# HGRN2 intra-chunk attention: assembling the level products into one score matrix per head, with a fused key and query scaling instruction

A Trainium2 kernel in raw Bass, reviewed for correctness before it was run.

## The reference

~~~python
import jax, jax.numpy as jnp
from jax import lax
import numpy as np
D_MODEL = 1024
BATCH = 1
SEQ = 512
DEPTH = 2
N_MIXERS = 2
NORM_EPS = 1e-6
MLA_HEADS = 8
MLA_Q_LORA = 384
MLA_KV_LORA = 256
MLA_NOPE = 128
MLA_ROPE = 64
MLA_V = 128
ROPE_THETA = 10000.0
ATTN_QBLOCK = 128
HG_HEADS = 8
HG_DK = D_MODEL // HG_HEADS
HG_DV = D_MODEL // HG_HEADS
HG_CHUNK = 64
PEER_HEADS = 8
PEER_NKEYS = 128
PEER_EXPERTS = PEER_NKEYS * PEER_NKEYS
PEER_QDIM = 256
PEER_HALF = PEER_QDIM // 2
PEER_TOPK = 16
PEER_TBLOCK = 128
kernel_name = 'hybrid_mla_hgrn2_peer'
def _rmsnorm(x, g):
    xf = x.astype(jnp.float32)
    y = xf * lax.rsqrt(jnp.mean(xf * xf, axis=-1, keepdims=True) + NORM_EPS)
    return (y * g.astype(jnp.float32)).astype(x.dtype)
def _rope_tables(positions):
    inv = ROPE_THETA ** (-jnp.arange(0, MLA_ROPE, 2, dtype=jnp.float32) / MLA_ROPE)
    ang = positions.astype(jnp.float32)[..., None] * inv
    return jnp.cos(ang), jnp.sin(ang)
def _rope(x, cos, sin):
    x1, x2 = jnp.split(x.astype(jnp.float32), 2, axis=-1)
    return jnp.concatenate([x1 * cos - x2 * sin, x2 * cos + x1 * sin], axis=-1).astype(x.dtype)
def _mla(h, cos, sin, w_in, q_norm, w_q_up, kv_norm, w_kv_up, w_out):
    B, S, _ = h.shape
    z = h @ w_in
    c_q = z[..., :MLA_Q_LORA]
    c_kv = z[..., MLA_Q_LORA:MLA_Q_LORA + MLA_KV_LORA]
    k_rope = _rope(z[..., MLA_Q_LORA + MLA_KV_LORA:], cos, sin)
    q = (_rmsnorm(c_q, q_norm) @ w_q_up).reshape(B, S, MLA_HEADS, MLA_NOPE + MLA_ROPE)
    q_nope = q[..., :MLA_NOPE]
    q_rope = _rope(q[..., MLA_NOPE:], cos[:, :, None], sin[:, :, None])
    kv = (_rmsnorm(c_kv, kv_norm) @ w_kv_up).reshape(B, S, MLA_HEADS, MLA_NOPE + MLA_V)
    k_nope = kv[..., :MLA_NOPE]
    v = kv[..., MLA_NOPE:]
    scale = (MLA_NOPE + MLA_ROPE) ** -0.5
    nb = S // ATTN_QBLOCK
    qn_b = (q_nope * scale).reshape(B, nb, ATTN_QBLOCK, MLA_HEADS, MLA_NOPE).swapaxes(0, 1)
    qr_b = (q_rope * scale).reshape(B, nb, ATTN_QBLOCK, MLA_HEADS, MLA_ROPE).swapaxes(0, 1)
    starts = jnp.arange(nb, dtype=jnp.int32) * ATTN_QBLOCK
    kpos = jnp.arange(S, dtype=jnp.int32)
    def block(args):
        qn, qr, start = args
        s = (jnp.einsum('bqhd,bkhd->bhqk', qn, k_nope)
             + jnp.einsum('bqhr,bkr->bhqk', qr, k_rope)).astype(jnp.float32)
        qpos = start + jnp.arange(ATTN_QBLOCK, dtype=jnp.int32)
        mask = kpos[None, :] <= qpos[:, None]
        s = jnp.where(mask, s, -jnp.inf)
        p = jax.nn.softmax(s, axis=-1).astype(v.dtype)
        return jnp.einsum('bhqk,bkhd->bqhd', p, v)
    o = lax.map(block, (qn_b, qr_b, starts))
    o = o.swapaxes(0, 1).reshape(B, S, MLA_HEADS * MLA_V)
    return o @ w_out
def _hgrn2(h, lb, w_in, out_norm, w_out):
    B, S, _ = h.shape
    F = HG_HEADS * HG_DK
    E = HG_HEADS * HG_DV
    z = h @ w_in
    q_pre = z[..., :F]
    f_pre = z[..., F:2 * F]
    i_in = z[..., 2 * F:2 * F + E]
    g_pre = z[..., 2 * F + E:]
    f = lb + (1.0 - lb) * jax.nn.sigmoid(f_pre.astype(jnp.float32))
    log_f = jnp.log(f)
    k = 1.0 - f
    q = jax.nn.silu(q_pre.astype(jnp.float32))
    v = i_in.astype(jnp.float32)
    nc = S // HG_CHUNK
    def chunks(t, d):
        return t.reshape(B, nc, HG_CHUNK, HG_HEADS, d).transpose(1, 0, 3, 2, 4)
    causal = jnp.tril(jnp.ones((HG_CHUNK, HG_CHUNK), dtype=bool))[:, :, None]
    def step(state, inp):
        qc, kc, vc, lfc = inp
        b = jnp.cumsum(lfc, axis=2)
        o_inter = jnp.einsum('bhtd,bhde->bhte', qc * jnp.exp(b), state)
        diff = b[:, :, :, None, :] - b[:, :, None, :, :]
        decay = jnp.where(causal, jnp.exp(jnp.where(causal, diff, 0.0)), 0.0)
        a = jnp.einsum('bhtd,bhsd,bhtsd->bhts', qc, kc, decay)
        o_intra = jnp.einsum('bhts,bhse->bhte', a, vc)
        b_last = b[:, :, -1:, :]
        state = (jnp.exp(b_last[:, :, 0, :])[..., None] * state
                 + jnp.einsum('bhsd,bhse->bhde', kc * jnp.exp(b_last - b), vc))
        return state, o_inter + o_intra
    state0 = jnp.zeros((B, HG_HEADS, HG_DK, HG_DV), jnp.float32)
    _, o = lax.scan(step, state0, (chunks(q, HG_DK), chunks(k, HG_DK), chunks(v, HG_DV), chunks(log_f, HG_DK)))
    o = o.transpose(1, 0, 3, 2, 4).reshape(B, S, HG_HEADS, HG_DV)
    o = o * lax.rsqrt(jnp.mean(o * o, axis=-1, keepdims=True) + NORM_EPS)
    o = o.reshape(B, S, E) * out_norm.astype(jnp.float32) * jax.nn.silu(g_pre.astype(jnp.float32))
    return o.astype(h.dtype) @ w_out
def _peer(h, w_q, sub_keys, u, v):
    B, S, D = h.shape
    xb = h.reshape(B * S // PEER_TBLOCK, PEER_TBLOCK, D)
    def block(xt):
        q = (xt @ w_q).reshape(PEER_TBLOCK, PEER_HEADS, 2, PEER_HALF)
        s = jnp.einsum('thpd,hpnd->thpn', q, sub_keys).astype(jnp.float32)
        s1, i1 = lax.top_k(s[:, :, 0], PEER_TOPK)
        s2, i2 = lax.top_k(s[:, :, 1], PEER_TOPK)
        cand = (s1[..., :, None] + s2[..., None, :]).reshape(PEER_TBLOCK, PEER_HEADS, PEER_TOPK * PEER_TOPK)
        cidx = (i1[..., :, None] * PEER_NKEYS + i2[..., None, :]).reshape(PEER_TBLOCK, PEER_HEADS, PEER_TOPK * PEER_TOPK)
        top, pos = lax.top_k(cand, PEER_TOPK)
        eidx = jnp.take_along_axis(cidx, pos, axis=-1)
        gates = jax.nn.softmax(top, axis=-1)
        act = jax.nn.gelu(jnp.einsum('td,thkd->thk', xt, u[eidx]).astype(jnp.float32), approximate=False)
        return jnp.einsum('thk,thkd->td', (gates * act).astype(xt.dtype), v[eidx])
    return lax.map(block, xb).reshape(B, S, D)
def setup_inputs(seed: int = 0) -> dict:
    key = jax.random.key(seed)
    ks = jax.random.split(key, 20)
    n_a = (DEPTH + N_MIXERS - 1) // N_MIXERS
    n_b = DEPTH // N_MIXERS
    F = HG_HEADS * HG_DK
    E = HG_HEADS * HG_DV
    def nrm(k, shape, scale):
        return jax.random.normal(k, shape, jnp.float32) * scale
    def gain(k, shape):
        return 1.0 + 0.02 * jax.random.normal(k, shape, jnp.float32)
    return {
        'x': nrm(ks[0], (BATCH, SEQ, D_MODEL), 1.0),
        'positions': jnp.broadcast_to(jnp.arange(SEQ, dtype=jnp.int32), (BATCH, SEQ)),
        'ln_mix': gain(ks[1], (DEPTH, D_MODEL)),
        'ln_ffn': gain(ks[2], (DEPTH, D_MODEL)),
        'ln_final': gain(ks[3], (D_MODEL,)),
        'mla_w_in': nrm(ks[4], (n_a, D_MODEL, MLA_Q_LORA + MLA_KV_LORA + MLA_ROPE), D_MODEL ** -0.5),
        'mla_q_norm': gain(ks[5], (n_a, MLA_Q_LORA)),
        'mla_w_q_up': nrm(ks[6], (n_a, MLA_Q_LORA, MLA_HEADS * (MLA_NOPE + MLA_ROPE)), MLA_Q_LORA ** -0.5),
        'mla_kv_norm': gain(ks[7], (n_a, MLA_KV_LORA)),
        'mla_w_kv_up': nrm(ks[8], (n_a, MLA_KV_LORA, MLA_HEADS * (MLA_NOPE + MLA_V)), MLA_KV_LORA ** -0.5),
        'mla_w_out': nrm(ks[9], (n_a, MLA_HEADS * MLA_V, D_MODEL), (MLA_HEADS * MLA_V) ** -0.5),
        'hg_w_in': nrm(ks[10], (n_b, D_MODEL, 2 * F + 2 * E), D_MODEL ** -0.5),
        'hg_lb': nrm(ks[11], (DEPTH, F), 0.5),
        'hg_out_norm': gain(ks[12], (n_b, E)),
        'hg_w_out': nrm(ks[13], (n_b, E, D_MODEL), E ** -0.5),
        'peer_w_q': nrm(ks[14], (DEPTH, D_MODEL, PEER_HEADS * PEER_QDIM), D_MODEL ** -0.5),
        'peer_sub_keys': nrm(ks[15], (DEPTH, PEER_HEADS, 2, PEER_NKEYS, PEER_HALF), PEER_HALF ** -0.5),
        'peer_u': nrm(ks[16], (DEPTH, PEER_EXPERTS, D_MODEL), D_MODEL ** -0.5),
        'peer_v': nrm(ks[17], (DEPTH, PEER_EXPERTS, D_MODEL), (PEER_HEADS * PEER_TOPK) ** -0.5),
    }
def reference(x, positions, ln_mix, ln_ffn, ln_final, mla_w_in, mla_q_norm, mla_w_q_up, mla_kv_norm,
              mla_w_kv_up, mla_w_out, hg_w_in, hg_lb, hg_out_norm, hg_w_out, peer_w_q, peer_sub_keys,
              peer_u, peer_v):
    cos, sin = _rope_tables(positions)
    p = jax.nn.softmax(hg_lb.astype(jnp.float32), axis=0)
    lb_all = jnp.cumsum(p, axis=0) - p[0:1]
    h = x
    for i in range(DEPTH):
        j = i // N_MIXERS
        hn = _rmsnorm(h, ln_mix[i])
        if i % N_MIXERS == 0:
            h = h + _mla(hn, cos, sin, mla_w_in[j], mla_q_norm[j], mla_w_q_up[j], mla_kv_norm[j],
                         mla_w_kv_up[j], mla_w_out[j])
        else:
            h = h + _hgrn2(hn, lb_all[i], hg_w_in[j], hg_out_norm[j], hg_w_out[j])
        h = h + _peer(_rmsnorm(h, ln_ffn[i]), peer_w_q[i], peer_sub_keys[i], peer_u[i], peer_v[i])
    return _rmsnorm(h, ln_final)
_drawn_inputs = setup_inputs
def setup_inputs(seed=0):
    import zlib
    import numpy as np
    out = dict(_drawn_inputs(seed))
    spreads = {}
    factors = {'ln_mix': 3.158,
     'ln_ffn': 41.147,
     'ln_final': 9.027,
     'mla_q_norm': 8.0,
     'mla_kv_norm': 8.0,
     'hg_out_norm': 18.052}
    for name, (base, spread) in spreads.items():
        noise = np.random.default_rng([zlib.crc32(name.encode()), seed]).standard_normal(out[name].shape)
        drawn = base * np.exp(spread * noise) if base else spread * noise
        out[name] = __import__('jax').numpy.asarray(drawn.astype(out[name].dtype))
    for name, factor in factors.items():
        out[name] = (out[name] * factor).astype(out[name].dtype)
    return out
~~~

## The kernel before

This version passed the check below.

Parts that the change does not touch are left out, as marked.

~~~python
from contextlib import ExitStack
import numpy as np
import concourse.bass as bass
from concourse import mybir
ALU = mybir.AluOpType
ACT = mybir.ActivationFunctionType
AX = mybir.AxisListType
F32 = mybir.dt.float32
F32R = mybir.dt.float32r
BF16 = mybir.dt.bfloat16
F16 = mybir.dt.float16
I32 = mybir.dt.int32
U32 = mybir.dt.uint32
P = 128
SEQ, DM = 512, 1024
TT = SEQ // P
KC = DM // P
HEADS = 8
EPS = 1e-6
Q_LORA, KV_LORA, NOPE, ROPE = 384, 256, 128, 64
QC, VC = Q_LORA // P, KV_LORA // P
ATT_SCALE = float(NOPE + ROPE) ** -0.5
THETA = 10000.0
NKEYS, TOPK = 128, 16
HK = HEADS * TOPK
AHEAD = 3
LEVELS = 7
STAIRS = 8 * TOPK + 8
LOWEST = -3.0e38
SMALLEST_F = 2.0 ** -63
INV_2PI = 1.0 / (2.0 * np.pi)
ROUNDER = 12582912.0
TWO_PI = [6.28125, 0.0019350051879882812]
TWO_PI.append(2.0 * np.pi - TWO_PI[0] - TWO_PI[1])
PI_BELOW = 3.1415925
RING = 4
GF = 4
GG = NKEYS // GF
DENSE_T = TT - 1
D = DENSE_T * P
FAR = TT - 1
QUADS = D // 4
HALF_QUADS = 8
HALF_TOK = 4 * HALF_QUADS
HALVES = QUADS // HALF_QUADS
ROWS = 6
EARLY_ROWS = 4
FIRST_GATHER = 12
FIRST_DVE_LOW = 28
ROUTES_AT = 32
FIRST_QUAD, END_QUAD = 36, 116
STREAM = [("z", 7), ("q_up", 6), ("k_up", 2), ("v_up", 2), ("mla_out", 8),
# ... lines 53 to 55 left out
BASE, N_TILES = {}, 0
# ... lines 57 to 59 left out
C_ID, C_ONE, C_IOTA, C_CAUSAL, C_INV, C_SGN, C_COLS = 0, 128, 256, 384, 512, 513, 514
G_NAMES = [("mix0", KC), ("ffn0", KC), ("mix1", KC), ("ffn1", KC), ("q", QC), ("kv", VC), ("out", KC),
           ("lb0", KC), ("lb1", KC)]
G_AT, G_COLS = {}, 0
# ... lines 64 to 66 left out
ARENA = 26272
M_LEVEL, M_IOTA, M_PAIR, M_COLS = SEQ, SEQ + 8 * P, SEQ + 9 * P, SEQ + 9 * P + 2 * TOPK
GATE_UNIT = 4096.0
# ... lines 70 to 78 left out
def lows_before(n):
    return sum(not low_by_dve(k) for k in range(n)), sum(low_by_dve(k) for k in range(n))
class Banks:
    def __init__(self):
        self.bank, self.before, self.ready, self.frees = {}, {}, {}, {}
        self.signals = 0
        self.count = {"act": 0, "dve": 0, "exp": 0, "state": 0, "kd": 0, "sum": 0}
        self.turn, self.last = {}, {}
    def add(self, key, frees, tile=None, banks=tuple(range(8))):
        n = self.turn.get(banks, 0)
        self.turn[banks] = n + 1
        bank = self.bank[key] = banks[n % len(banks)]
        self.before[key] = self.last.get(bank)
        self.last[bank] = key
        if tile is None:
            self.signals += 1
            self.ready[key] = ("ps_ready", self.signals)
        else:
            self.ready[key] = ("tile_used", tile + 1)
        self.count[frees] += 1
        self.frees[key] = (frees, self.count[frees])
def recurrence():
    for n in range(8 * HEADS + 2):
        h, p = divmod(n, 8)
        if n < 8 * HEADS:
            if p == 1:
                yield "kd", h, 0
            yield "a", h, p
            if p == 2:
                yield "st", h, 0
        if n >= 2:
            yield ("values", *divmod(n - 2, 8))
            if (n - 2) % 8 == 7:
                yield "ho", (n - 2) // 8, 0
        if n % 8 == 0 and n >= 16:
            yield "hss", n // 8 - 2, 0
    yield "hss", HEADS - 1, 0
def plan():
    b = Banks()
    def norm(k):
        for c in range(KC):
            b.add(("xT", k, c), "dve")
    def eight(name, last_tile, frees):
        for n in range(8):
            b.add((name, n), frees, last_tile if n == 7 else None)
    norm(0)
    for m in range(7):
        if m == 6:
            b.add(("zss", 0), "dve")
            b.add(("zss", 1), "dve")
        b.add(("z", m), "dve" if m >= 5 else "act", BASE["z"] + m)
    for m in range(16):
        end = 3 * m + 2
        b.add(("q_up", m), "act" if m < 8 else "dve", BASE["q_up"] + end // 8 if end % 8 == 7 else None)
    for m in range(8):
        end = 2 * m + 1
        b.add(("k_up", m), "act", BASE["k_up"] + end // 8 if end % 8 == 7 else None)
    eight("v_up", BASE["v_up"] + VC - 1, "act")
    for n in range(4 * HEADS + AHEAD + 1):
        if n < 4 * HEADS:
            b.add(("s", n), "exp", None, (0, 1, 2, 3))
        if AHEAD <= n < 4 * HEADS + AHEAD:
            b.add(("pT", n - AHEAD), "act", None, (4, 5))
        if n > AHEAD and (n - AHEAD) % 4 == 0:
            b.add(("o", (n - AHEAD) // 4 - 1), "dve", None, (6, 7))
    eight("mla_out", BASE["mla_out"] + 7, "dve")
# ... lines 145 to 163 left out
    for what, h, p in recurrence():
        if what == "a":
            b.add(("a", h, p), "dve", None, (0, 1, 2, 3))
        elif what != "values":
            b.add((what, h), *{"kd": ("kd", None, (4,)), "st": ("state", None, (5,)),
                               "ho": ("act", None, (6, 7)), "hss": ("sum", None, (5,))}[what])
    eight("hg_out", BASE["hg_out"] + 7, "dve")
    peer(1)
    return b
def model(nc, x, pos, consts, masks, gains, fgain, frows, mla_t, hg_t, pq_t, keys_t, u_t, u_rows, v_t, out):
    jobs = plan()
    ctx = ExitStack()
    with ctx:
        def sb(name, shape, dt=F32):
            return ctx.enter_context(nc.sbuf_tensor(name, shape, dt))
        sems = {}
        def sem(name):
            if name not in sems:
                sems[name] = ctx.enter_context(nc.semaphore(name))
            return sems[name]
        acts_dram = nc.dram_tensor("acts_dram", [NKEYS, P, D], F32, kind="Internal").ap()
        gates_dram = nc.dram_tensor("gates_dram", [GG, P, HALVES, GF, HALF_TOK], F32, kind="Internal").ap()
        PS = ctx.enter_context(nc.psum_tensor("PS", [P, 8, 512], F32))
        w_raw = sb("w_raw", [P, RING, 1024])
        w_hi = sb("w_hi", [P, RING, 1024], F32R)
        w_lo = sb("w_lo", [P, RING, 1024], F32R)
        x_hi = sb("x_hi", [P, KC, SEQ], F32R)
        x_lo = sb("x_lo", [P, KC, SEQ], F32R)
        resid = sb("resid", [P, TT, DM])
        const = sb("const", [P, C_COLS])
        mask_bits = sb("mask_bits", [P, M_COLS], mybir.dt.uint16)
        mask = mask_bits[:, :].bitcast(BF16)
        gain = sb("gain", [P, G_COLS])
        stat = sb("stat", [P, 16])
        arena = sb("arena", [P, ARENA])
        row_top, row_rec, row_bias, row_sum = (
            [stat[:, AHEAD * n + k:AHEAD * n + k + 1] for k in range(AHEAD)] for n in range(4))
# ... lines 201 to 203 left out
        causal = const[:, C_CAUSAL:C_CAUSAL + P]
        keep = mask[:, 0:SEQ]
        iota_pairs = mask[:, M_IOTA:M_PAIR].rearrange("p (e w) -> p e w", w=2)
        pair16 = mask[:, M_PAIR:M_COLS].rearrange("p (a w) -> p a w", w=2)
        level_mask = [mask[:, SEQ + P * n:SEQ + P * (n + 1)] for n in range(8)]
        def f32(ap):
            return ap.bitcast(F32)
        def cut(offset, *shape):
            n = int(np.prod(shape))
            ap = arena[:, offset:offset + n]
            if len(shape) == 1:
                return ap
            names = "abcd"[:len(shape)]
            return ap.rearrange(f"p ({' '.join(names)}) -> p {' '.join(names)}", **dict(zip(names, shape)))
        zT = cut(0, 7, SEQ)
        cosT, sinT = cut(3584, SEQ), cut(4096, SEQ)
        tmp = cut(4608, 4, SEQ)
        qn, kn = cut(6656, HEADS, SEQ), cut(10752, HEADS, SEQ)
        qr, kr = cut(14848, 4, SEQ), cut(16896, SEQ)
        vtok = cut(17408, TT, DM)
        pT = cut(21504, 2, TT, SEQ)
        prob = cut(0, AHEAD, SEQ)
        posi = tmp[:, 1, :].bitcast(I32)
        scaled = cut(22176, TT, DM)
        act_st = cut(0, RING, D)
        act_ld = cut(RING * D, RING, D)
        keysT = cut(0, 16, NKEYS)
        gate_st = cut(3072, 2, GG, GF, HALF_TOK)
        gate_ld = cut(3072, 2, HALVES, GF, HALF_TOK)
        cand = cut(3072, HEADS, STAIRS)
        hot = cut(4160, TOPK * HK // 2).bitcast(F16).rearrange("p (a n) -> p a n", a=TOPK)
        list_ids = cut(5184, 256).bitcast(F16).rearrange("p (s a h w) -> p s a h w", s=2, a=TOPK, h=HEADS)
        place = cut(5440, HK).bitcast(F16).rearrange("p (s n) -> p s n", s=2)
        scores = cut(7168, 4, TT, NKEYS)
        qT = cut(9216, 2, SEQ)
        row_id = cut(10496, HK)
        val = cut(11264, TT, 16, TOPK)
        ixu = cut(12288, TT, 16, TOPK).bitcast(U32)
        top = cut(13312, TT, HEADS, TOPK)
        halfu = cut(5568, 3, HK).bitcast(U32)
        halff = cut(5952, 3, HK)
        posu = halfu[:, 2, :]
        ids = cut(14464, 2, TT, HK)
        gsum = cut(15488, 32)
        row_at = cut(15520, HK).bitcast(U32)
        far_act, far_gelu, far_w = cut(15648, HK), cut(15776, HK), cut(15904, HK)
        routeT = cut(16032, 4 * D).bitcast(F16).rearrange("p (n t w) -> p n t w", n=4, w=2)
        onehot1 = cut(17568, 1024).bitcast(F16).rearrange("p (o t e) -> p o t e", o=2, t=8)
        same2 = cut(18592, 512).bitcast(F16).rearrange("p (t e) -> p t e", t=8)
        onehot2 = cut(19104, 2048).bitcast(F16).rearrange("p (o n t e) -> p o n t e", o=2, n=2, t=8)
        product = cut(17568, RING, D)
        far_gain = cut(17568, DM)
        far_x = cut(21152, DM)
        row = [cut(22176 + DM * n, DM) for n in range(EARLY_ROWS)]
        row += [cut(11264 + DM * n, DM) for n in range(ROWS - EARLY_ROWS)]
        gq, gk, gb, gg_, gv = (cut(4096 * n, HEADS, SEQ) for n in range(5))
        vrec = gv.rearrange("p a b -> p (a b)").rearrange("p (t d) -> p t d", t=TT)
        R0 = 20480
        e_all, diff, xx = cut(R0, 2, SEQ), cut(R0 + 1024, 2, SEQ), cut(R0 + 2048, 2, SEQ)
        kdec, kdT = cut(R0 + 3072, SEQ), cut(R0 + 3584, TT, P)
        a_sb = cut(R0 + 4096, 2, SEQ)
        state = cut(R0 + 5120, 3, P)
        lbt = cut(R0 + 5504, 4, KC)
        final_gain = cut(0, DM)
        final = cut(1024, TT, DM)
        ps_ready, tile_used = sem("ps_ready"), sem("tile_used")
        freed = {who: sem(f"{who}_freed") for who in ("act", "dve", "exp", "state", "kd", "sum")}
        hi_ready, pool_low, dve_low = sem("hi_ready"), sem("pool_low"), sem("dve_low")
        landed = [sem(f"landed{n}") for n in range(RING)]
        x_in = [sem(f"x_in{t}") for t in range(TT)]
        act_stored = [sem(f"act_stored{n}") for n in range(RING)]
        act_loaded = [sem(f"act_loaded{n}") for n in range(RING)]
        gate_stored = [sem(f"gate_stored{n}") for n in range(2)]
        gate_loaded = [sem(f"gate_loaded{n}") for n in range(2)]
        row_in = [sem(f"row_in{n}") for n in range(ROWS)]
        gelu_done = sem("gelu_done")
        gate_moved = sem("gate_moved")
        gates_made = sem("gates_made")
        onehots = sem("onehots")
        def chunked(ap):
            return ap.rearrange("p (c t) -> p c t", t=P)
        def PSb(key):
            return PS[:, jobs.bank[key], :]
        def ready(eng, key):
            name, count = jobs.ready[key]
            eng.wait_ge(sem(name), count)
        def free(ins, key):
            return ins.then_inc(freed[jobs.frees[key][0]], 1)
        def was_freed(eng, key):
            frees, count = jobs.frees[key]
            eng.wait_ge(freed[frees], count)
# ... lines 295 to 303 left out
        def row_consumed(eng, layer, k):
            if k < HK:
                eng.wait_ge(sem("dotted"), HK * layer + k + 1)
            else:
                eng.wait_ge(sem("far_added"), HK * layer + k - HK + 1)
        def product_at(ap, c):
            r, col = (c % RING % 2) * 4, D if c % RING < 2 else 0
            return ap[:, r:r + DENSE_T, col:col + P]
        u_at, v_at = u_rows, v_t.rearrange("l c p d -> (l c p) d")
        blocks = {
            "z": mla_t, "pq0": pq_t[0], "u0": u_t[0], "v0": v_t[0], "hg_q": hg_t, "pq1": pq_t[1],
            "u1": u_t[1], "v1": v_t[1],
# ... lines 316 to 318 left out
        def _(sp):
            def load_tile(n, src, slot):
                if n >= RING:
                    wait_low(sp, n - RING)
                sp.dma_start(w_raw[:, slot, :], src).then_inc(landed[slot], 16)
            def load_range(name, count, first=0):
                tiles = blocks[name]
                for k in range(first, first + count):
                    load_tile(BASE[name] + k, tiles[k], (BASE[name] + k) % RING)
# ... lines 328 to 333 left out
            load_range("z", 23, 2)
            sp.dma_start(mask_bits[:, :], masks).then_inc(sem("mask_in"), 16)
            def experts(layer):
                u, v = blocks[f"u{layer}"], blocks[f"v{layer}"]
                bu, bv = BASE[f"u{layer}"], BASE[f"v{layer}"]
                load_range(f"pq{layer}", RING)
                was_freed(sp, ("mla_out", 7) if layer == 0 else ("hg_out", 7))
                sp.dma_start(keysT, keys_t[layer]).then_inc(sem("keys_in"), 16)
                sp.dma_start(far_gain, frows[layer:layer + 1, :].partition_broadcast(P))\
# ... lines 343 to 392 left out
        def _(pool):
# ... lines 394 to 416 left out
            def take_diff(n):
                h, k = divmod(n, 8)
                if n >= 2:
                    if (n - 2) % 8 == 0:
                        pool.wait_ge(sem("k_decayed"), (n - 2) // 8 + 1)
                    else:
                        pool.wait_ge(sem("level_x"), (n - 2) // 8 * LEVELS + (n - 2) % 8)
                d = diff[:, n % 2, :]
                if k == 0:
# ... lines 426 to 428 left out
                else:
                    m = P >> k
                    bb = gb[:, h, :].rearrange("p (b m) -> p b m", m=2 * m)
                    ins = pool.tensor_tensor(d.rearrange("p (b m) -> p b m", m=2 * m), bb,
                                             bb[:, :, m - 1:m].broadcast_to([P, SEQ // (2 * m), 2 * m]),
                                             ALU.subtract)
                ins.then_inc(sem("level_diff"), 1)
            lows(0, BASE["u0"] + FIRST_GATHER)
            gathers(0)
# ... lines 438 to 447 left out
        def _(act):
            step = [0]
            def chain(ins):
                step[0] += 1
                ins.then_inc(sem("act_step"), 1)
                act.wait_ge(sem("act_step"), step[0])
            def high(n, slot, lap):
# ... lines 455 to 630 left out
            for h in range(HEADS):
                act.wait_ge(sem("forget"), h + 1)
                if h >= 2:
                    act.wait_ge(sem("cumulated"), h - 1)
                act.activation(diff[:, h % 2, :], gb[:, h, :], ACT.Ln).then_inc(sem("forget_log"), 1)
            for n in range(8):
                next_high(BASE["hg_i"] + n)
# ... lines 638 to 644 left out
            for h in range(HEADS):
                act.wait_ge(sem("cumulated"), h + 1)
                if h >= 2:
                    was_freed(act, ("st", h - 2))
                    act.wait_ge(sem("q_decayed"), h - 1)
                act.activation(e_all[:, h % 2, :], gb[:, h, :], ACT.Exp).then_inc(sem("decay"), 1)
                for k in range(8):
                    n = 8 * h + k
# ... lines 653 to 666 left out
            def head_root(h):
                was_freed(act, ("hss", h))
                act.activation(gk[:, h, :], gk[:, h, :], ACT.Sqrt).then_inc(sem("head_root"), 1)
            def gated_high(h):
                act.wait_ge(sem("gated"), h + 1)
                act.activation(x_hi[:, h, :], gq[:, h, :], ACT.Copy).then_inc(sem("gated_high"), 1)
            head_root(0)
            head_root(1)
# ... lines 675 to 686 left out
        def _(dve):
            step = [0]
            def chain(ins):
                step[0] += 1
                ins.then_inc(sem("dve_step"), 1)
                dve.wait_ge(sem("dve_step"), step[0])
            def wide(ap, shape, at):
                return ap.unsqueeze(at).broadcast_to(shape)
            def mean_square(k, t):
# ... lines 696 to 751 left out
            chain(dve.tensor_scalar(sinT, sinT, const[:, C_SGN:C_SGN + 1], None, ALU.mult))
            def rotate(dst, raw, swapped, key):
                if raw is not None:
                    chain(dve.tensor_tensor(dst, raw, cosT, ALU.mult))
# ... lines 756 to 822 left out
            free(dve.tensor_tensor(x_lo[:, h, :], PSb(("o", h)), f32(x_hi[:, h, :]), ALU.subtract), ("o", h))
            def sixteen(values, places, source, groups):
                for half in range(2):
                    part = slice(8 * half, 8 * half + 8)
# ... lines 827 to 868 left out
            def experts(layer):
# ... lines 870 to 905 left out
                def make_onehots(o):
# ... lines 907 to 910 left out
                    def slots(n):
                        return wide(routeT[:, n, 8 * o:8 * o + 8], full, 2)
                    def pairs(ap):
                        return ap.rearrange("p t (e w) -> p t e w", w=2)
                    if o or layer:
# ... lines 916 to 930 left out
                def far_weights(b):
                    part = slice(b * HK // 4, (b + 1) * HK // 4)
                    dve.wait_ge(sem("far_gelu"), 4 * layer + b + 1)
                    chain(dve.tensor_tensor(far_w[:, part], far_gelu[:, part],
# ... lines 935 to 958 left out
                for s in range(FIRST_DVE_LOW - RING + 1, 2 * NKEYS):
# ... lines 960 to 963 left out
                    if s == ROUTES_AT + 1:
                        routes()
                    while octet < QUADS // 2 and 2 * octet < quads_before(s + 2):
                        make_onehots(octet)
                        octet += 1
# ... lines 969 to 983 left out
            dve.wait_ge(sem("bound"), 1)
            both = gain[:, G_AT["lb0"]:G_AT["lb0"] + 2 * KC].rearrange("p (s k) -> p s k", s=2)
            dve.tensor_tensor(lbt[:, 0:2, :], both, wide(lbt[:, 2, :], [P, 2, KC], 1), ALU.subtract)\
               .then_inc(sem("bound_less_max"), 1)
            dve.wait_ge(sem("bound_exp"), 1)
            chain(dve.tensor_tensor(lbt[:, 2, :], lbt[:, 0, :], lbt[:, 1, :], ALU.add))
            chain(dve.reciprocal(lbt[:, 2, :], lbt[:, 2, :]))
            chain(dve.tensor_tensor(lbt[:, 0:2, :], lbt[:, 0:2, :], wide(lbt[:, 2, :], [P, 2, KC], 1), ALU.mult))
            chain(dve.tensor_tensor(lbt[:, 1, :], lbt[:, 0, :], lbt[:, 1, :], ALU.add))
            chain(dve.tensor_tensor(lbt[:, 1, :], lbt[:, 1, :], lbt[:, 0, :], ALU.subtract))
            chain(dve.tensor_scalar(lbt[:, 3, :], lbt[:, 1, :], -1.0, 1.0, ALU.mult, ALU.add))
            for h in range(HEADS):
                was_freed(dve, ("hg_f", h))
                chain(dve.tensor_scalar(gb[:, h, :], gb[:, h, :], lbt[:, 3, h:h + 1], lbt[:, 1, h:h + 1],
                                        ALU.mult, ALU.add))
                chain(dve.tensor_scalar(gk[:, h, :], gb[:, h, :], -1.0, 1.0, ALU.mult, ALU.add))
                dve.tensor_scalar(gb[:, h, :], gb[:, h, :], SMALLEST_F, None, ALU.max)\
                   .then_inc(sem("forget"), 1)
            dve.wait_ge(sem("mask_in"), 16)
            for h in range(HEADS):
                dve.wait_ge(sem("forget_log"), h + 1)
                dve.tensor_tensor_scan(gb[:, h, :], keep, diff[:, h % 2, :], 0.0, ALU.mult, ALU.add)\
                   .then_inc(sem("cumulated"), 1)
            dve.wait_ge(sem("cumulated"), HEADS)
            def scale_level(n):
                h, k = divmod(n, 8)
                d = diff[:, n % 2, :]
                dve.wait_ge(sem("level_exp"), n + 1)
                if k == 0:
                    dve.tensor_tensor(kdec, gk[:, h, :], d, ALU.mult).then_inc(sem("k_decayed"), 1)
                    return
                x = h * LEVELS + k - 1
                if x >= 2:
                    ready(dve, ("a", (x - 2) // LEVELS, (x - 2) % LEVELS + 1))
                def halves(ap):
                    return ap.rearrange("p (b s m) -> p b s m", s=2, m=P >> k)
                for half, src in enumerate((gk, gq)):
                    ins = dve.tensor_tensor(halves(xx[:, x % 2, :])[:, :, half],
                                            halves(src[:, h, :])[:, :, half], halves(d)[:, :, half], ALU.mult)
                ins.then_inc(sem("level_x"), 1)
            def mask_level(n):
                h, p = divmod(n, 8)
                ready(dve, ("a", h, p))
                if n >= 2:
                    dve.wait_ge(sem("a_used"), n - 1)
                w = P // 2 if p else P
                free(dve.tensor_tensor(a_sb[:, n % 2, 0:TT * w].rearrange("p (c t) -> p c t", t=w),
                                       PSb(("a", h, p))[:, 0:TT * w].rearrange("p (c t) -> p c t", t=w),
                                       level_mask[(p - 1) % 8][:, 0:w].unsqueeze(1).broadcast_to([P, TT, w]),
                                       ALU.mult), ("a", h, p))
            def states(h):
                ready(dve, ("st", h))
                st = PSb(("st", h))
                if h >= 1:
                    ready(dve, ("ho", h - 1))
                chain(dve.tensor_copy(state[:, 0, :], st[:, 0:P]))
                for c in (1, 2):
                    ins = dve.scalar_tensor_tensor(state[:, c, :], state[:, c - 1, :],
                                                   e_all[:, h % 2, c * P + P - 1:c * P + P],
                                                   st[:, c * P:(c + 1) * P], ALU.mult, ALU.add)
                    chain(ins) if c == 1 else free(ins, ("st", h))
            def head_square(h):
                was_freed(dve, ("ho", h))
                dve.tensor_tensor(gk[:, h, :], gq[:, h, :], gq[:, h, :], ALU.mult).then_inc(sem("head_sq"), 1)
                dve.wait_ge(sem("head_sq"), h + 1)
                was_freed(dve, ("hg_g", h))
                g = G_AT["out"] + h
                chain(dve.scalar_tensor_tensor(gq[:, h, :], gq[:, h, :], gain[:, g:g + 1], gg_[:, h, :],
                                               ALU.mult, ALU.mult))
            def head_mean(h):
                ready(dve, ("hss", h))
                free(dve.tensor_scalar(gk[:, h, :], PSb(("hss", h)), 1.0 / P, EPS, ALU.mult, ALU.add),
                     ("hss", h))
            def gated_low(h):
                dve.wait_ge(sem("gated_high"), h + 1)
                dve.tensor_tensor(x_lo[:, h, :], gq[:, h, :], f32(x_hi[:, h, :]), ALU.subtract)\
                   .then_inc(sem("gated_low"), 1)
            for n in range(8 * HEADS):
                h, k = divmod(n, 8)
                scale_level(n)
                if n >= 2:
                    mask_level(n - 2)
                if k == 1 and h >= 2:
                    head_mean(h - 2)
                if k == 4 and h >= 1:
                    head_square(h - 1)
                if k == 5:
                    dve.wait_ge(sem("decay"), h + 1)
                    states(h)
                if k == 7:
                    dve.wait_ge(sem("level_x"), (h + 1) * LEVELS)
                    dve.tensor_tensor(gq[:, h, :], gq[:, h, :], e_all[:, h % 2, :], ALU.mult)\
                       .then_inc(sem("q_decayed"), 1)
            mask_level(8 * HEADS - 2)
            mask_level(8 * HEADS - 1)
            for h in range(HEADS):
# ... lines 1080 to 1083 left out
                dve.wait_ge(sem("head_root"), h + 1)
                chain(dve.reciprocal(gk[:, h, :], gk[:, h, :]))
                dve.tensor_tensor(gq[:, h, :], gq[:, h, :], gk[:, h, :], ALU.mult).then_inc(sem("gated"), 1)
                if h >= 1:
                    gated_low(h - 1)
# ... lines 1089 to 1100 left out
        def _(pe):
            def begin(key):
                if jobs.before[key] is not None:
                    was_freed(pe, jobs.before[key])
            def end(mm, key):
                mm.then_inc(sem(jobs.ready[key][0]), 1)
            def three(ps, wh, wl, xh, xl, start, stop):
                pe.matmul(ps, wh, xh, start=start, stop=False)
                pe.matmul(ps, wh, xl, start=False, stop=False)
                return pe.matmul(ps, wl, xh, start=False, stop=stop)
            def across(ps, slot, normed=None):
                cols = ps.shape[-1]
                for kc in range(KC):
                    if normed is not None:
                        was_freed(pe, ("xT", normed, kc))
                    w = slice(kc * P, (kc + 1) * P)
                    mm = three(ps, w_hi[:, slot, w], w_lo[:, slot, w], x_hi[:, kc, 0:cols], x_lo[:, kc, 0:cols],
                               kc == 0, kc == KC - 1)
                return mm
            def projection(name, m, normed=None):
                n = BASE[name] + m
                wait_low(pe, n)
                begin((name, m))
                end(across(PSb((name, m)), n % RING, normed if m == 0 else None), (name, m))
            def token_major(name, kcs, x_at, x_wait):
                for kc in range(kcs):
# ... lines 1127 to 1129 left out
                    rows(lambda n: PSb((name, n)), tile % RING, x_at + kc, kc == 0, kc == kcs - 1,
                         (lambda mm, n: end(mm, (name, n))) if kc == kcs - 1 else None,
                         (lambda n: begin((name, n))) if kc == 0 else None)
            def rows(bank, slot, xc, start, stop, signal, first=None):
                for n in range(8):
                    if first:
                        first(n)
                    t, w = slice(n // 2 * P, n // 2 * P + P), slice(n % 2 * 512, n % 2 * 512 + 512)
                    mm = three(bank(n), x_hi[:, xc, t], x_lo[:, xc, t], w_hi[:, slot, w],
                               w_lo[:, slot, w], start, stop)
# ... lines 1140 to 1214 left out
            def experts(layer):
# ... lines 1216 to 1220 left out
                for n in range(17):
                    if n < 16:
                        key = (f"pq{layer}", n)
                        wait_low(pe, bq + n)
                        begin(key)
                        end(across(PSb(key), (bq + n) % RING, 2 * layer + 1 if n == 0 else None), key)
                    if n >= 1:
                        key = (f"sc{layer}", n - 1)
                        begin(key)
                        was_freed(pe, (f"pq{layer}", n - 1))
                        for t in range(TT):
                            mm = pe.matmul(PSb(key)[:, t * P:(t + 1) * P], qT[:, (n - 1) % 2, t * P:(t + 1) * P],
                                           keysT[:, n - 1, :], start=True, stop=True)
                        end(mm, key)
                was_freed(pe, (f"sc{layer}", 15))
                def route_rows():
                    for n in range(3):
                        pe.wait_ge(*((sem("routed"), layer + 1) if n < 2 else (sem("gates"), layer + 1)))
                        for t in range(DENSE_T):
                            src = ids[:, n, t, :] if n < 2 else top[:, t].rearrange("p h k -> p (h k)")
                            mm = pe.transpose(PS[:, 4 + n, t * P:(t + 1) * P], src, ident)
                        mm.then_inc(sem("routeT_ps"), 1)
                def spread(q):
# ... lines 1244 to 1261 left out
                for c in range(NKEYS):
# ... lines 1263 to 1265 left out
                    for n in range(2 * DENSE_T):
                        if c == 0 and n == 4:
                            pe.wait_ge(gelu_done, NKEYS * (layer + 1) + 2)
                        key, w = (f"v{layer}", n), slice(n % 2 * 512, n % 2 * 512 + 512)
                        mm = three(PSb(key), xh[:, n // 2], xl[:, n // 2], w_hi[:, (bv + c) % RING, w],
                                   w_lo[:, (bv + c) % RING, w], c == 0, c == NKEYS - 1)
# ... lines 1272 to 1281 left out
            token_major("hg_i", 8, 0, lambda kc: None)
            was_freed(pe, ("hg_i", 7))
            def upper(ap, p):
                return ap.rearrange("p (b s m) -> p b s m", s=2, m=P >> p)[:, :, 1]
            for what, h, p in recurrence():
                if what == "kd":
                    begin(("kd", h))
                    pe.wait_ge(sem("k_decayed"), h + 1)
                    for c in range(TT):
                        mm = pe.transpose(PSb(("kd", h))[:, c * P:(c + 1) * P], kdec[:, c * P:(c + 1) * P],
                                          ident)
                    end(mm, ("kd", h))
                elif what == "a":
                    begin(("a", h, p))
                    x = h * LEVELS + p - 1
                    if p:
                        pe.wait_ge(sem("level_x"), x + 1)
                    for c in range(TT):
                        t = slice(c * P, (c + 1) * P)
                        if p:
                            both = xx[:, x % 2, t]
                            mm = pe.matmul(PSb(("a", h, p))[:, c * P // 2:(c + 1) * P // 2], both,
                                           upper(both, p), start=True, stop=True)
                        else:
                            mm = pe.matmul(PSb(("a", h, p))[:, t], gk[:, h, t], gq[:, h, t], start=True,
                                           stop=True)
                    end(mm, ("a", h, p))
                elif what == "st":
                    begin(("st", h))
                    was_freed(pe, ("kd", h))
                    for c in range(TT - 1):
                        mm = pe.matmul(PSb(("st", h))[:, c * P:(c + 1) * P], kdT[:, c, :],
                                       vrec[:, c, h * P:(h + 1) * P], start=True, stop=True)
                    end(mm, ("st", h))
                elif what == "hss":
                    begin(("hss", h))
                    pe.wait_ge(sem("head_sq"), h + 1)
                    end(pe.matmul(PSb(("hss", h)), ones, gk[:, h, :], start=True, stop=True), ("hss", h))
                elif what == "values":
                    if p == 0:
                        begin(("ho", h))
                    was_freed(pe, ("a", h, p))
                    for c in range(TT):
                        w = P // 2 if p else P
                        dst = PSb(("ho", h))[:, c * P:(c + 1) * P]
                        mm = pe.matmul(upper(dst, p) if p else dst, vrec[:, c, h * P:(h + 1) * P],
                                       a_sb[:, (8 * h + p) % 2, c * w:(c + 1) * w],
                                       start=p == 0 and c == 0, stop=False, skip_group_check=True)
                    mm.then_inc(sem("a_used"), 1)
                else:
                    was_freed(pe, ("st", h))
                    pe.wait_ge(sem("q_decayed"), h + 1)
                    for c in range(1, TT):
                        t = slice(c * P, (c + 1) * P)
                        mm = pe.matmul(PSb(("ho", h))[:, t], state[:, c - 1, :], gq[:, h, t], start=False,
                                       stop=c == TT - 1, skip_group_check=True)
                    end(mm, ("ho", h))
            token_major("hg_out", 8, 0, lambda kc: pe.wait_ge(sem("gated_low"), kc + 1))
            experts(1)
def _constants():
    c = np.zeros((P, C_COLS), np.float32)
    c[:, C_ID:C_ID + P] = np.eye(P)
    c[:, C_ONE:C_ONE + P] = 1.0
    c[:, C_IOTA:C_IOTA + P] = np.arange(P)
    c[:, C_CAUSAL:C_CAUSAL + P] = np.where(np.arange(P)[None, :] <= np.arange(P)[:, None], 0.0, -1e30)
    row = np.arange(P) % ROPE
    inv = np.float32(THETA) ** (-np.arange(0, ROPE, 2, dtype=np.float32) / np.float32(ROPE))
    c[:, C_INV] = inv[row % (ROPE // 2)]
    c[:, C_SGN] = np.where(row < ROPE // 2, -1.0, 1.0)
    m = np.zeros((P, M_COLS), np.float32)
    m[:, 0:SEQ] = (np.arange(SEQ) % P != 0)
    s, t = np.arange(P)[:, None], np.arange(P)[None, :]
    for lv in range(LEVELS):
        half = P >> (lv + 1)
        keep = (s // (2 * half) == t // (2 * half)) & (s // half % 2 == 0)
        m[:, SEQ + P * lv:SEQ + P * lv + P // 2] = keep[:, np.arange(P) // half % 2 == 1]
    m[:, SEQ + P * LEVELS:M_IOTA] = (s == t)
    m[:, M_IOTA:M_PAIR] = np.arange(P)
    m[:, M_PAIR:] = np.repeat(np.arange(TOPK), 2)
# ... lines 1361 to 1370 left out
def kernel(**inputs):
# ... lines 1372 to 1404 left out
    arrays = {f"in_{k}": np.ascontiguousarray(v) for k, v in arrays.items()}
    nc = _bacc.Bacc("TRN2", target_bir_lowering=False, num_devices=1)
    args = [nc.dram_tensor(k, v.shape, _mybir.dt.from_np(v.dtype), kind="ExternalInput").ap()
            for k, v in arrays.items()]
    args.append(nc.dram_tensor("out_0", (SEQ, DM), _mybir.dt.float32, kind="ExternalOutput").ap())
    model(nc, *args)
    got = _run(nc, [arrays], core_ids=[0]).results[0]["out_0"]
    return got.reshape(1, SEQ, DM)
~~~

## The change

The recurrence formerly masked each of the eight level products separately and multiplied each with the values. Now VectorE builds one complete score matrix per head in `a_sb`: the diagonal product is masked into place, and the seven levels are then copied over it under their masks. TensorE needs only one set of four value matmuls per head instead of eight. The two half-width scalings of keys and queries also become one instruction, by placing `gk` directly before `gq` and reading both through one access pattern.

~~~diff
--- before.py
+++ after.py
@@ -105,12 +105,11 @@
                 yield "kd", h, 0
             yield "a", h, p
             if p == 2:
                 yield "st", h, 0
-        if n >= 2:
-            yield ("values", *divmod(n - 2, 8))
-            if (n - 2) % 8 == 7:
-                yield "ho", (n - 2) // 8, 0
+        if n >= 2 and (n - 2) % 8 == 7:
+            yield "values", (n - 2) // 8, 0
+            yield "ho", (n - 2) // 8, 0
         if n % 8 == 0 and n >= 16:
             yield "hss", n // 8 - 2, 0
     yield "hss", HEADS - 1, 0
 def plan():
@@ -255,9 +254,13 @@
         far_gain = cut(17568, DM)
         far_x = cut(21152, DM)
         row = [cut(22176 + DM * n, DM) for n in range(EARLY_ROWS)]
         row += [cut(11264 + DM * n, DM) for n in range(ROWS - EARLY_ROWS)]
-        gq, gk, gb, gg_, gv = (cut(4096 * n, HEADS, SEQ) for n in range(5))
+        gk, gq, gb, gg_, gv = (cut(4096 * n, HEADS, SEQ) for n in range(5))
+        def keys_and_queries(h, m):
+            both = arena[:, h * SEQ:h * SEQ + SEQ]
+            return bass.AP(both.tensor, both.offset,
+                           [list(both.ap[0]), [2 * m, SEQ // (2 * m)], [HEADS * SEQ + m, 2], [1, m]])
         vrec = gv.rearrange("p a b -> p (a b)").rearrange("p (t d) -> p t d", t=TT)
         R0 = 20480
         e_all, diff, xx = cut(R0, 2, SEQ), cut(R0 + 1024, 2, SEQ), cut(R0 + 2048, 2, SEQ)
         kdec, kdT = cut(R0 + 3072, SEQ), cut(R0 + 3584, TT, P)
@@ -1016,22 +1019,28 @@
                 if x >= 2:
                     ready(dve, ("a", (x - 2) // LEVELS, (x - 2) % LEVELS + 1))
                 def halves(ap):
                     return ap.rearrange("p (b s m) -> p b s m", s=2, m=P >> k)
-                for half, src in enumerate((gk, gq)):
-                    ins = dve.tensor_tensor(halves(xx[:, x % 2, :])[:, :, half],
-                                            halves(src[:, h, :])[:, :, half], halves(d)[:, :, half], ALU.mult)
-                ins.then_inc(sem("level_x"), 1)
+                dve.tensor_tensor(halves(xx[:, x % 2, :]), keys_and_queries(h, P >> k), halves(d), ALU.mult)\
+                   .then_inc(sem("level_x"), 1)
             def mask_level(n):
                 h, p = divmod(n, 8)
                 ready(dve, ("a", h, p))
-                if n >= 2:
-                    dve.wait_ge(sem("a_used"), n - 1)
-                w = P // 2 if p else P
-                free(dve.tensor_tensor(a_sb[:, n % 2, 0:TT * w].rearrange("p (c t) -> p c t", t=w),
-                                       PSb(("a", h, p))[:, 0:TT * w].rearrange("p (c t) -> p c t", t=w),
-                                       level_mask[(p - 1) % 8][:, 0:w].unsqueeze(1).broadcast_to([P, TT, w]),
-                                       ALU.mult), ("a", h, p))
+                if p == 0:
+                    if h >= 2:
+                        dve.wait_ge(sem("a_used"), h - 1)
+                    free(dve.tensor_tensor(chunked(a_sb[:, h % 2, :]), chunked(PSb(("a", h, p))),
+                                           level_mask[LEVELS].unsqueeze(1).broadcast_to([P, TT, P]), ALU.mult),
+                         ("a", h, p))
+                    was_freed(dve, ("a", h, p))
+                    return
+                m, half = P >> p, P // 2
+                blocks = half // m
+                kept = a_sb[:, h % 2, :].rearrange("p (c b s m) -> p c b s m", c=TT, s=2, m=m)[:, :, :, 1]
+                given = PSb(("a", h, p))[:, 0:TT * half].rearrange("p (c b m) -> p c b m", c=TT, m=m)
+                where = mask_bits[:, M_LEVEL + P * (p - 1):M_LEVEL + P * (p - 1) + half]
+                where = where.rearrange("p (b m) -> p b m", m=m).unsqueeze(1).broadcast_to([P, TT, blocks, m])
+                free(dve.copy_predicated(kept, where, given), ("a", h, p))
             def states(h):
                 ready(dve, ("st", h))
                 st = PSb(("st", h))
                 if h >= 1:
@@ -1317,17 +1326,14 @@
                     begin(("hss", h))
                     pe.wait_ge(sem("head_sq"), h + 1)
                     end(pe.matmul(PSb(("hss", h)), ones, gk[:, h, :], start=True, stop=True), ("hss", h))
                 elif what == "values":
-                    if p == 0:
-                        begin(("ho", h))
-                    was_freed(pe, ("a", h, p))
+                    begin(("ho", h))
+                    was_freed(pe, ("a", h, LEVELS))
                     for c in range(TT):
-                        w = P // 2 if p else P
-                        dst = PSb(("ho", h))[:, c * P:(c + 1) * P]
-                        mm = pe.matmul(upper(dst, p) if p else dst, vrec[:, c, h * P:(h + 1) * P],
-                                       a_sb[:, (8 * h + p) % 2, c * w:(c + 1) * w],
-                                       start=p == 0 and c == 0, stop=False, skip_group_check=True)
+                        t = slice(c * P, (c + 1) * P)
+                        mm = pe.matmul(PSb(("ho", h))[:, t], vrec[:, c, h * P:(h + 1) * P], a_sb[:, h % 2, t],
+                                       start=c == 0, stop=False, skip_group_check=True)
                     mm.then_inc(sem("a_used"), 1)
                 else:
                     was_freed(pe, ("st", h))
                     pe.wait_ge(sem("q_decayed"), h + 1)
~~~

## The check

The check is the build for the chip, then a run in the instruction-level simulator with its race detector on. The run must end, and the outputs must be finite and agree with the reference within bounds. The ways it can end:

A. it passes
B. a data race: two accesses to the same memory (SBUF, PSUM or DRAM) that nothing orders, a PSUM bank conflict among them
C. a semaphore race: a wait that different increments can meet, or an increment or clear that is not ordered with a wait and can change what the wait sees
D. deadlock or hang: instructions wait on each other for ever, whether the build finds the cycle, the simulator stops, or the run times out
E. NaN or inf turns up in an output or on the way
F. wrong values: finite, but they differ from the reference by more than the check allows
G. a read of memory that was never written or still holds another tile's data, or an access out of bounds
H. the build refuses the kernel: no space, an operand or instruction that the hardware rules do not allow, or a check of the builder such as low-precision accumulation
I. the chip stops the program with an error

## The review, before the run

**Index algebra.** `gk` is now at 0 and `gq` at 4096. In `keys_and_queries`, s=0 reads `gk[h, 2mb+j]`. s=1 adds `HEADS*SEQ + m` and reads `gq[h, 2mb+m+j]`, the same halves as the old loop. The largest index is 8191, inside the arena row, and there are three free dimensions. Swapping the two arrays is safe against earlier and later users of the region. Their writes start after the norm that follows the experts, and `keysT` waits for `("hg_out", 7)`.

**Score matrix.** For p=0, `level_mask[LEVELS]` is the identity, so all 512 columns are written. For p≥1, `kept`, `given` and `where` are all [128, 4, 64/m, m]. bf16 1.0 is a nonzero uint16, so it works as a predicate. Every pair s<t belongs to exactly one level, so the values come out right if the writes land in order. `given` reads 256 columns, all written by the four matmuls. Only one tensor input is in PSUM.

**PSUM.** `start=c == 0` clears the bank's bits and chunks 1 to 3 overwrite. The state matmuls then accumulate. `begin(("ho", h))` still waits for the previous user of the bank.

**Counts.** `a_used` now rises once per head. The wait `h - 1` means values(h-2) is done, which matches `a_sb[:, h % 2]`. Values(h) waits for `("a", h, LEVELS)`, which DVE frees at trip 8h+9 after the scaling that PE needs first. There is no cycle. In the recurrence only "a" uses the `dve` free count, so its order matches the plan. Reuse of `kdec` is still ordered by later `ready(("a", ...))` waits, without the old `a_used`.

**Least trusted: successive `copy_predicated` writes to one `a_sb` half.** Before, consecutive levels alternated between the two halves of `a_sb`, and reuse was ordered through PE by `a_used`. Now eight instructions write the same 512 columns. Only the first is fenced, by `was_freed(dve, ("a", h, p))` followed by `return`. Per chunk, p=1 writes columns 64..127 and p=2 writes 32..63 and 96..127. Both patterns name 96..127 on all 128 partitions. The masks make the selected elements disjoint, but the access patterns overlap.

Does anything order them?
- mask(8h+1) runs in DVE trip k=3 and mask(8h+2) in k=4.
- `level_exp` for 8h+4 goes back through the Pool difference to `level_x` of scale(8h+2). DVE issued that before mask(8h+1).
- `ready` of `("a", h, 2)` implies that same scale and the release of a(8h-2) in the four-bank rotation.
- The first fence comes only after mask(8h+2): `head_square` at k=4, and for h=0 not even that.
- mask(8h+4) and mask(8h+5) are open as well, because the `level_x` wait at k=7 comes after both.

So only program order on VectorE separates them. The Trainium skill page "VectorE: DVE Perf Modes" says the pipeline drain does not make a same-engine read-after-write safe.

The kernel itself fences even weaker same-engine hazards. `dve.wait_ge(sem("head_sq"), h + 1)` and `dve.wait_ge(sem("level_x"), (h + 1) * LEVELS)` guard nothing but a read followed by an in-place write. A detector working on access patterns should report two unordered writes here. If the predicated copy also rereads its destination, the hazard is real. The repair is a `was_freed` on the previous level's key before each predicated copy.

**Other doubts.** The mask dtype accepted by `copy_predicated` and the hand-built `bass.AP` could be refused by the build. If accesses were compared as bounding ranges, the wide `gk`..`gq` read would also meet the evacuation of the previous head's output. Nothing suggests NaN.

Chances: A 0.30, B 0.58, C 0.01, D 0.02, E 0.01, F 0.03, G 0.01, H 0.04, I 0.00

Forecast: B

## The result

The version failed with a data race.

~~~text
RaceCondition: Single-core race (core 0)
WRITE(arena) without proper synchronization with prior op WRITE(arena) which is DVE instruction #1858, but this WRITE is only synchronized with DVE instructions through #1856.
Prior Instruction I-13694 : DVE CopyPredicated wait:S[ps_ready]>=163 out=[dt.float32@arena_set+24640:[[26272, 128], [128, 4], [1, 64]]] in=[dt.uint16@mask_bits_set+512:[[1696, 128], [0, 4], [1, 64]], dt.float32@PS_set+512:[[4096, 128], [1, 256]]]  update:S[dve_freed]++1
Current Instruction I-13699 : DVE CopyPredicated wait:S[ps_ready]>=164 out=[dt.float32@arena_set+24608:[[26272, 128], [64, 8], [1, 32]]] in=[dt.uint16@mask_bits_set+640:[[1696, 128], [0, 4], [1, 64]], dt.float32@PS_set+1024:[[4096, 128], [1, 256]]]  update:S[dve_freed]++1
Prior Instruction Traceback:
  File 
~~~

## The repair

A later version passed the same check. Against the failing version:

~~~diff
--- before.py
+++ after.py
@@ -1025,20 +1025,20 @@
             def mask_level(n):
                 h, p = divmod(n, 8)
                 ready(dve, ("a", h, p))
                 if p == 0:
                     if h >= 2:
                         dve.wait_ge(sem("a_used"), h - 1)
                     free(dve.tensor_tensor(chunked(a_sb[:, h % 2, :]), chunked(PSb(("a", h, p))),
                                            level_mask[LEVELS].unsqueeze(1).broadcast_to([P, TT, P]), ALU.mult),
                          ("a", h, p))
-                    was_freed(dve, ("a", h, p))
                     return
+                was_freed(dve, ("a", h, p - 1))
                 m, half = P >> p, P // 2
                 blocks = half // m
                 kept = a_sb[:, h % 2, :].rearrange("p (c b s m) -> p c b s m", c=TT, s=2, m=m)[:, :, :, 1]
                 given = PSb(("a", h, p))[:, 0:TT * half].rearrange("p (c b m) -> p c b m", c=TT, m=m)
                 where = mask_bits[:, M_LEVEL + P * (p - 1):M_LEVEL + P * (p - 1) + half]
                 where = where.rearrange("p (b m) -> p b m", m=m).unsqueeze(1).broadcast_to([P, TT, blocks, m])
                 free(dve.copy_predicated(kept, where, given), ("a", h, p))
             def states(h):
                 ready(dve, ("st", h))
~~~

## Why

**The fault.** Every level now writes into the same 512 columns of `a_sb[:, h % 2, :]`. Within `mask_level`, nothing but their place in the VectorE stream orders consecutive `copy_predicated` instructions; a few pairs, such as levels 3 and 4 with the chained `states(h)` between them, are fenced by other work. The failing `mask_level` has one fence, `was_freed(dve, ("a", h, p))`. It sits in the `p == 0` branch, before `return`, so it orders the levels after the diagonal, but no level after another.

**The two instructions.** `a_sb` starts at `R0 + 4096` = 24576.

- The prior write, at 24640 with `[[26272, 128], [128, 4], [1, 64]]`, starts at offset 64. That is p=1: columns 64..127 of each of the four chunks.
- The current write, at 24608 with `[64, 8], [1, 32]`, starts at offset 32. That is p=2: columns 32..63 and 96..127 of each chunk.

Both name columns 96..127 on all 128 partitions.

The head can be counted. The waits are `ps_ready` 163 and 164, which are consecutive. For h ≥ 1 the recurrence yields `"ho"` between `a(h,1)` and `a(h,2)`, and this job takes a signal of its own. Only h=0 gives consecutive numbers, so the run stopped at the first such pair, level 1 against level 2 of head 0.

**Order of events on VectorE.**

1. Trip 2 issues `scale_level(2)`, `mask_level(0)` and the fence on the diagonal.
2. Trip 3 issues `scale_level(3)` and `mask_level(1)`, the prior write.
3. Trip 4 issues `scale_level(4)`, then `mask_level(2)`, the current write.

The waits before the last write do not cover `mask_level(1)`.

- `level_exp` ≥ 5 follows the Pool's `take_diff(4)`, which waits for `level_x` ≥ 2. That is `scale_level(2)`.
- `ready` of `("a", 0, 2)` needs the same `level_x` ≥ 2 on TensorE.
- The diagonal's fence reaches only `mask_level(0)`.

This agrees with "only synchronized with DVE instructions through #1856" against prior #1858. Counted back from `mask_level(1)` as #1858, `scale_level(3)` is #1857 and `mask_level(0)` is #1856.

The masks select disjoint elements, but the message lists whole output patterns, and these overlap.

**The repair.** `was_freed(dve, ("a", h, p - 1))` stands before every predicated copy. Each level's `free(...)` increments `dve_freed` on completion, and in the recurrence only the "a" jobs use that count. The wait therefore means that the previous level's write has finished, and the chain covers all earlier levels. The deleted fence in the `p == 0` branch is the same wait moved to p=1.

This cures the missing order rather than hiding it: a real completion wait is added and the data flow is unchanged. The next head but one was already ordered through `a_used` and `("a", h, LEVELS)`.

The `gk`/`gq` swap, `keys_and_queries`, the fused scaling and the merged value matmuls are unchanged in the passing version, so they had no part in the failure.

**Not settled.** Later pairs would probably have been reported too, for example levels 4 and 5, or the last two calls after the loop. The run stopped at the first one, and a fence on only that pair was not run.

## On a chip

Nothing shown settles it: the masks select disjoint elements, so harm would need the predicated copy to write back unselected elements that it had read before the previous level landed. The Trainium skill page "VectorE: DVE Perf Modes" measured stale same-engine reads without a semaphore and says one intervening VectorE instruction removes them; by the code another VectorE instruction, nearly always a `scale_level`, stands between all consecutive level copies except the last two calls after the loop. Real damage looks unlikely outside that last pair, but it is not excluded.

## The review in hindsight

The forecast was right. The deciding step was listing the columns of p=1 and p=2, finding 96..127 in both, and then following each wait back to see that "The first fence comes only after mask(8h+2)". Comparing with the kernel's own fences, `head_sq` and `level_x`, suggested that same-engine program order does not count as ordering here.

One flaw lies in the sentence "If the predicated copy also rereads its destination, the hazard is real." It leaves out that `scale_level(n)` runs before `mask_level(n - 2)` in each trip. Another VectorE instruction therefore separates nearly all pairs, and the cited page names that as enough to remove the staleness it measured. Only `mask_level(8 * HEADS - 2)` and `mask_level(8 * HEADS - 1)` follow each other directly. This weakens the claim about the chip and does not touch the forecast.

The doubts about the mask dtype, the hand-built `bass.AP` and bounding ranges were closed by the repaired version, which keeps all three and passes.

## What to carry to other kernels

When separate buffers are merged into one that several instructions fill in turn, check every consecutive pair of writers, not just the first. In this hand-synchronised kernel the detector wanted a semaphore wait even between two VectorE writes whose access patterns overlap. A mask that makes the selected elements disjoint did not help, because the detector reported overlap between whole access patterns. Write out the columns of two neighbouring writers, then trace each wait between them to the last instruction it proves complete.
